# A change to a kernel

A Trainium2 kernel in raw Bass. Each change is traced through the code before it is run; then its result is given, and at the end why.

## The inputs

From the reference program:

~~~python
D_MODEL = 1024
BATCH = 1
SEQ = 512
DEPTH = 1
CHUNK = 64
N_PREV_CHUNKS = 8
BAND = (N_PREV_CHUNKS + 1) * CHUNK
HEAD_DIM = 64
H_A = 8
H_B = 4
V_DIM_B = 2 * HEAD_DIM
W_A = H_A * HEAD_DIM
QK_B = H_B * 2 * HEAD_DIM
W_B = H_B * V_DIM_B
REL_CLIP = 128
N_REL = 2 * REL_CLIP + 1
ROT_DIM = HEAD_DIM // 4
ROPE_THETA = 500000.0
D_FF = 4 * D_MODEL
Q_BLOCK = 128
LN_EPS = 1e-5
RMS_EPS = 1e-5
NEG_INF = -1e30
DEEPNORM_ALPHA = (2.0 * DEPTH) ** 0.25
DEEPNORM_BETA = (8.0 * DEPTH) ** -0.25
N_GATES = 2
IN_COLS = 3 * W_A + 2 * QK_B + W_B + N_GATES * D_MODEL
GDN_HEADS = 4
GDN_HEAD_DIM = 128
GDN_WIDTH = GDN_HEADS * GDN_HEAD_DIM
GDN_CONV = 4
GDN_CHUNK = 64
DIL_HEADS = 8
DIL_HEAD_DIM = 64
DIL_WIDTH = DIL_HEADS * DIL_HEAD_DIM
DIL_PATTERNS = ((128, 1), (512, 4), (2048, 16))
BAND_BLOCK = 128
MIX_WIDTH = GDN_WIDTH + DIL_WIDTH
IN_COLS_2 = 3 * GDN_WIDTH + GDN_WIDTH + 2 * GDN_HEADS + 3 * DIL_WIDTH
D_FF_2 = 2816
FFN_CONV = 3
EPS = 1e-6
_drawn_inputs = setup_inputs
def setup_inputs(seed=0):
    out = dict(first_inputs(seed))
    for name, value in second_inputs(seed + 1).items():
        if name != "x":
            out[name + "_2"] = value
    return out
def setup_inputs(seed=0):
    import zlib
    import numpy as np
    out = dict(_drawn_inputs(seed))
    spreads = {}
    factors = {'b_gate': 5.35,
     'rel_bias': 2.824,
     'lambda_q1': 64.0,
     'lambda_q2': 3.346,
     'lambda_k2': 5.142,
     'subln_g': 3.553,
     'norm1_w_2': 3.73,
     'gdn_norm_w_2': 6.157,
     'norm2_w_2': 10.81,
     'final_norm_w_2': 8.017}
    for name, (base, spread) in spreads.items():
        noise = np.random.default_rng([zlib.crc32(name.encode()), seed]).standard_normal(out[name].shape)
        drawn = base * np.exp(spread * noise) if base else spread * noise
        out[name] = __import__('jax').numpy.asarray(drawn.astype(out[name].dtype))
    for name, factor in factors.items():
        out[name] = (out[name] * factor).astype(out[name].dtype)
    return out
~~~

## The kernel

This version passes the check below. Parts that the changes do not touch are left out, as marked.

~~~python
import math
from contextlib import ExitStack
import numpy as np
import concourse.bass as bass
from concourse import mybir
F32 = mybir.dt.float32
F32R = mybir.dt.float32r
I32 = mybir.dt.int32
ALU = mybir.AluOpType
ACT = mybir.ActivationFunctionType
AX = mybir.AxisListType
S = 512
# ... lines 13 to 53 left out
    mult = ((dist >= 0) & (dist <= 128)).astype(np.float64)
# ... lines 55 to 61 left out
PANELS = [("w_in", i) for u in range(4) for i in (u, 4 + u, 8 + u)]
# ... lines 63 to 66 left out
def ff_order(total, group, ahead):
    seq, done, groups = [], 0, -(-total // group)
# ... lines 69 to 86 left out
PANELS += [qkv_2(11, j) for j in range(3)]
PANELS += [("w_in_2", i) for i in (12, 13, 14, 15)]
PANELS += [("w_o_2", i) for i in range(8)]
for _kind, _i in FF2:
    if _kind == "up":
        PANELS += [("w_up", _i), ("w_up", 22 + _i)]
# ... lines 93 to 98 stand in the diff
LOW_AT = 3
def steps_of(name):
    return {"w_down_end": 6}.get(name, 8)
def k_order(name):
    return (4, 5, 6, 7, 0, 1, 2, 3) if name == "w_o_2" else tuple(range(steps_of(name)))
# ... lines 104 to 108 left out
def order_of_work():
    work, side, later = [], [], []
    st = {"loads": 0, "splits": 0, "lows": 0, "taken": 0, "done": 0}
    def do(*item):
        work.append(item)
# ... lines 114 to 126 left out
    def ready_weights(upto):
        while st["splits"] < min(len(PANELS), upto) and st["splits"] - HL < st["done"]:
            while st["loads"] < min(len(PANELS), st["splits"] + RAW):
                load_weights()
            do("split", st["splits"])
            st["splits"] += 1
    def low_weights(upto=None):
# ... lines 134 to 139 stand in the diff
        ready_weights(n + HL)
        if st["lows"] <= n:
            low_weights()
        st["taken"] += 1
        return n
    def project(name, i, steps=0, flush_at=3, then=None, between=(), low_at=LOW_AT):
# ... lines 146 to 148 left out
        for p, k in enumerate(k_order(name)):
# ... lines 150 to 156 left out
                    do(*item)
            if p < many - 1:
# ... lines 159 to 168 stand in the diff
            do("panel", n)
        many = steps_of(names[0][0])
# ... lines 171 to 261 left out
    first = [take("w_in", i) for i in (0, 4, 8)]
# ... lines 263 to 291 left out
        later.append(lambda u=u: start(side, unit_a, u))
# ... lines 293 to 306 left out
        later.append(lambda u=u: start(side, unit_b, u))
# ... lines 308 to 320 left out
        for half in (range(4), range(4, 8)):
# ... lines 322 to 331 left out
    def residual(name, tag, sums):
        first = project_first([(name, i) for i in range(BEGUN)], 4)
# ... lines 334 to 337 left out
    def layer_norm(norm, high, low):
# ... lines 339 to 351 left out
        for i in range(8):
# ... lines 353 to 363 left out
            if norm == 1:
                do("sum", 2, i)
            if i == 4:
                ready_weights(st["taken"] + HL)
                low_weights()
# ... lines 369 to 378 stand in the diff
                do("down", n)
                if i == 3:
                    do("sum", 1, m)
# ... lines 382 to 490 left out
        later.append(lambda h=h: do("siluend", h))
# ... lines 492 to 494 left out
        for _ in range(7):
# ... lines 496 to 499 left out
        for _ in range(6):
# ... lines 501 to 526 left out
        later.append(lambda h=h: do("siluend", h))
# ... lines 528 to 534 left out
    first = project_first([("w_o_2", i) for i in range(BEGUN)], 0, (
# ... lines 536 to 553 left out
    for kind, i in FF2:
# ... lines 555 to 566 left out
        else:
            if started:
                taps3()
            if i == 2:
                flush()
                first = project_first([("w_down_end", m) for m in range(BEGUN)])
# ... lines 573 to 609 left out
def at(*item):
    return RANK[item]
# ... lines 612 to 654 left out
for _shared, _kinds in SHARED.items():
    _count = 0
    for _item in WORK:
# ... lines 658 to 664 stand in the diff
           "scan1": "C", "scan2": "C", "scano": "Q", "scan2odd": "Q", "gated": "T", "sums2": "S", "rowcopy": "X", "idle": "S"}
SECOND = {"decay2": ("kk", "kq"), "scan2": ("scan2odd",)}
PAIRED = ("inv0", "inva", "invb", "solve", "solvek")
def place_banks():
    rings, bank, before, holds = {"X": (5,), "Q": (7,), "U": (7,)}, {}, {}, {}
    turn = dict.fromkeys("PSTOXQUCDI", 0)
    def place(item):
        ring = RING_OF[item[0]]
        b = rings[ring][turn[ring] % len(rings[ring])]
        turn[ring] += 1
        bank[item] = b
        before[item] = holds.get(b)
# ... lines 677 to 728 left out
GATE_HOMES = (41, 42, 43, 44, 45, 46, 47, 32, 33, 34, 35, 20, 21, 37, 38, 39)
STRIP_B, COS, SIN, ANG, TURN = 36, 37, 38, 39, 40
# ... lines 731 to 736 stand in the diff
DEC, EG, LT, AT, GT = 32, 8, 24, 20, 32
STATE, UU, STRIP_D = 8, 10, 48
# ... lines 739 to 745 stand in the diff
for _name, _n in (("soft", 96), ("freq", 2), ("lam", 8), ("lt", 128), ("sub", 1), ("half", 16), ("warm", 1), ("ss", 32),
                  ("ln", 32), ("rms", 16), ("cw", 48), ("rn", 32), ("ba", 32), ("bet", 16), ("al", 16), ("e1", 16),
# ... lines 748 to 755 left out
    def wait_ge(self, sem, value):
        if value > self.seen.get(sem.name, 0):
            self.e.wait_ge(sem, value)
            self.seen[sem.name] = value
# ... lines 760 to 766 left out
def build(nc, a, out):
    ctx = ExitStack()
# ... lines 769 to 774 stand in the diff
            pass
        Xf = sb("Xf", [128, 12, 512])
        Wraw = sb("Wraw", [128, RAW, 1024])
        Whi = sb("Whi", [128, HL, 1024], F32R)
        Wlo = sb("Wlo", [128, HL, 1024], F32R)
# ... lines 780 to 784 left out
        SG = Signals(nc, ctx)
# ... lines 786 to 790 left out
        def F(i):
            return Fm[:, i, :] if i < XF else Xf[:, i - XF, :]
        def R(i):
# ... lines 794 to 799 stand in the diff
            return sm[:, SM[name] + first:SM[name] + first + n]
        def col(name, i=0):
# ... lines 802 to 814 left out
        def half(r):
# ... lines 816 to 824 left out
        XT, XN = slice(0, 256), slice(256, 512)
# ... lines 826 to 864 left out
        def parts_of(name, i, k):
# ... lines 866 to 872 left out
                return (SG["merged_hi"], at("merge", k)), (SG["merged_lo"], at("mergelow", k))
            if name == "w_ff1":
# ... lines 875 to 881 stand in the diff
                if k < 4:
# ... lines 883 to 886 left out
            j = (8 * (i // 8) if name == "w_down" else 16) + k
            return (SG["hid2_hi"], at("gated2", j)), (SG["hid2_lo"], at("gated2", j))
        def high_part(n, k):
# ... lines 890 to 895 stand in the diff
                for kind in ("plain", "ropein", "gate"):
# ... lines 897 to 900 left out
            if name == "w_o":
# ... lines 902 to 909 stand in the diff
                if i < 16:
                    return SG["zin"], at("silu", i - 12)
                return SG["scaled"], at("scaled", 8 + i % 4, (i - 16) // 4)
            if name == "w_o_2":
# ... lines 914 to 921 stand in the diff
            if j >= 6:
                w.wait_ge(SG["out_p"], j - 5)
            else:
                w.wait_ge(SG["out_v"], j + 1)
# ... lines 926 to 931 stand in the diff
                if PANELS[i[0]][0] == "w_down_end":
                    return [(SG["down2_b"], at("down2b", *i))]
                return [(SG["merge_b"], at("merge", PANELS[i[0]][1]))]
            if kind == "score":
                return [(SG["masked"], at(*item))]
            if kind == "babank":
# ... lines 938 to 999 left out
        def made(u, j):
# ... lines 1001 to 1019 left out
        def affined(norm, j):
            if norm == 0 or j % 2:
                return SG["affine"], at("affine", norm, j)
            return SG["affine_v"], at("affinev", norm, j)
# ... lines 1024 to 1063 left out
        def q_freed(w, u, j):
            if 4 <= u < 8 and j < 2:
                w.wait_ge(SG["scored"], at("score", u - 4, 7))
            if 2 <= u < 8 and j == 2:
                w.wait_ge(SG["vturned"], at("vturn", u - 2))
        def tensor_engine(e):
# ... lines 1070 to 1075 stand in the diff
                if BEFORE[item] is not None:
                    for s, v in let_go(BEFORE[item]):
                        w.wait_ge(s, v)
            for what, *i in WORK:
                if what == "mm":
                    n, k = i
                    name, j = PANELS[n]
                    w.wait_ge(SG["w_hi"], n + 1)
                    w.wait_ge(*low_part(n))
# ... lines 1085 to 1089 left out
                    for part in parts_of(name, j, k):
                        w.wait_ge(*part)
                    b = bank("panelb" if split else "panel", n)
                    hi, lo = (x[:, n % HL, 128 * k:128 * k + 128] for x in (Whi, Wlo))
                    b = b[:, tokens_of(name, j)]
                    xh, xl = (x[:, tokens_of(name, j)] for x in features(name, j, k))
                    order = k_order(name)
                    first = k == order[0] or (split and k == 4)
                    last = k == order[-1]
                    mm(b, lo, xh, first, False)
                    mm(b, hi, xl, False, False)
# ... lines 1101 to 1106 stand in the diff
                        bank_free("panelb", n)
                    hi, lo = (x[:, n % HL, 128 * k:128 * k + 128] for x in (Whi, Wlo))
                    xh, xl = (x[:, LATER] for x in features(*PANELS[n], k))
                    b = bank("panelb", n)[:, LATER]
                    mm(b, lo, xh, k == 0, False)
                    mm(b, hi, xl, False, False)
# ... lines 1113 to 1115 left out
                elif what == "mmhigh":
# ... lines 1117 to 1121 left out
                    high, _ = parts_of(name, j, k)
                    w.wait_ge(*high)
                    hi, lo = (x[:, n % HL, 128 * k:128 * k + 128] for x in (Whi, Wlo))
                    mm(bank("panel", n), hi, features(name, j, k)[0], k == 0, False)
                    w.wait_ge(*((SG["first_lo"], 1) if n == 0 and k < 4 else low_part(n)))
                    mm(bank("panel", n), lo, features(name, j, k)[0], False, False)
                elif what == "mmlow":
                    n, k = i
                    name, j = PANELS[n]
                    _, low = parts_of(name, j, k)
                    w.wait_ge(*low)
                    last = k == steps_of(name) - 1
                    m = mm(bank("panel", n), Whi[:, n % HL, 128 * k:128 * k + 128], features(name, j, k)[1], False, last)
                    if last:
                        m.then_inc(SG["panel"], 1)
                elif what == "vturn":
                    u, = i
                    w.wait_ge(*made(u, 2))
# ... lines 1140 to 1145 left out
                elif what == "score":
# ... lines 1147 to 1149 left out
                    w.wait_ge(*made(u, 0))
                    w.wait_ge(*made(u, 1))
# ... lines 1152 to 1418 left out
                elif what == "gated":
                    h, = i
                    w.wait_ge(*sig("rmsed_g", "rmsn", h))
                    bank_free("gated", h)
                    for _, s in tiles4():
                        m = tr(bank("gated", h)[:, s], F(VTM + h)[:, s])
                    m.then_inc(SG["gated_turned"], 1)
        def scalar_engine(e):
            w = Waits(e)
# ... lines 1428 to 1442 stand in the diff
                    e.dma_start(F(j), a["x"][128 * j:128 * j + 128, :]).then_inc(SG[f"x_landed{j}"], 16)
                elif what == "splitfirst":
                    w.wait_ge(SG["first_landed"], 16)
                    act(Whi[:, 0, 0:512], Wraw[:, 0, 0:512]).then_inc(SG["first_hi"], 1)
                elif what == "xsplit":
                    j, = i
                    w.wait_ge(SG[f"x_landed{j}"], 16)
                    act(R(2 * j), F(j)).then_inc(SG["x_hi"], 1)
# ... lines 1451 to 1462 left out
                elif what == "vturn":
                    u, = i
                    w.wait_ge(SG["vturned"], at("vturn", u))
                    if 4 <= u < 8:
                        w.wait_ge(SG["valued"], at("value", u - 4, 3))
                    if u == 8:
                        w.wait_ge(*sig("baturned", "baturn"))
                    act(F(HOMES[u][3]), bank("vturn", u)).then_inc(SG["vt"], 1)
# ... lines 1471 to 1476 left out
                elif what == "turn":
                    u, j = i
                    n = 128 * (j // 2 + 1)
                    w.wait_ge(SG["turned"], at("turn", u, j))
# ... lines 1481 to 1483 left out
                    act(F(pt_home(u, j))[:, 0:n], bank("turn", u, j)[:, 0:n]).then_inc(SG["pt"], 1)
# ... lines 1485 to 1513 left out
                elif what == "gate":
# ... lines 1515 to 1517 left out
                    w.wait_ge(*sig("half", "halfgate"))
                    if 7 <= j < 11:
                        w.wait_ge(SG["masked"], at("score", 3, 7))
                    if 11 <= j < 13:
                        w.wait_ge(SG["vturned"], at("vturn", 7))
                    if j >= 13:
                        w.wait_ge(SG["roped"], at("rope", panel_of(7, 1)))
                    act(F(GATE_HOMES[j]), b, ACT.Tanh, bias=small("half", j), scale=0.5).then_inc(SG["gate"], 1)
                elif what == "merge":
                    j, = i
                    w.wait_ge(SG["gates_added"], at("merge", j))
                    act(R(2 * j), F(GATE_HOMES[j])).then_inc(SG["merged_hi"], 1)
                elif what == "sum":
# ... lines 1531 to 1535 left out
                    if j == 0:
# ... lines 1537 to 1540 left out
                        act(F(SUM2), sum_src(tag, j), ACT.Square).then_inc(SG["sq"], 1)
                    else:
# ... lines 1543 to 1545 left out
                        cols = sum_cols(tag, j)
                        act(F(SQ + r % 3)[:, cols], sum_src(tag, j)[:, cols], ACT.Square).then_inc(SG["sq"], 1)
# ... lines 1548 to 1551 left out
                elif what == "affine":
# ... lines 1553 to 1555 left out
                    w.wait_ge(SG["y_hi" if norm == 0 else "x2_hi"], j + 1)
                    act(F(j), F(j), ACT.Identity, bias=col(b, j), scale=col(g, j)).then_inc(SG["affine"], 1)
                elif what == "splity":
# ... lines 1559 to 1574 stand in the diff
                    w.wait_ge(*sig("gains", "gains"))
                    act(R(2 * j), F(j), ACT.Identity, bias=small("gains", 8 + j), scale=small("gains", j)).then_inc(SG["x2_hi"], 1)
# ... lines 1577 to 1582 left out
                elif what == "rmsrows" and i[0] != 4:
                    t_, = i
                    of, cols = ("rowcopy", LATER) if t_ == 5 else ("rmsrows", slice(0, 512))
                    w.wait_ge(*sig(of, "rmsrows", t_))
                    act(F({2: R1, 3: R2, 5: R3}[t_])[:, cols], bank(of, t_)[:, cols]).then_inc(SG["a_norm"], 1)
# ... lines 1588 to 1598 left out
                elif what == "tokens2":
# ... lines 1600 to 1603 left out
                    if j < 8:
                        if j > 0:
                            w.wait_ge(SG["sq_rn"], 4 * j)
                        for t, s in tiles4():
                            act(F(27)[:, s], b[:, s], ACT.Square, accum_out=small("rn", 4 * j + t)).then_inc(SG["sq_rn"], 1)
# ... lines 1609 to 1671 left out
                elif what == "sqg":
# ... lines 1673 to 1676 left out
                    for p in range(2):
                        j = 2 * p + s % 2
                        b = (s // 2) % 4
                        act(F(JUNK_D)[:, 256 * (s % 2) + 128 * p:256 * (s % 2) + 128 * p + 128], F(VTM + j)[:, 128 * b:128 * b + 128],
                            ACT.Square, accum_out=small("ss", 8 + 4 * j + b)).then_inc(SG["sq_g"], 1)
# ... lines 1682 to 1691 left out
                elif what == "gated":
                    h, = i
                    if h % 2:
                        w.wait_ge(SG["gatedz"], at("gated", h))
                        for z in (h - 1, h):
                            act(R(gated_home(z)), F(Z[z])).then_inc(SG["gated_hi"], 1)
                elif what == "splitx3":
                    j, = i
                    w.wait_ge(SG["mixed2"], at("mixed2", NTH["w_o_2", j]))
                    act(R(2 * j), F(X2 + j), scale=col("n2", j)).then_inc(SG["x3_hi"], 1)
# ... lines 1702 to 1709 left out
                elif what == "gated2":
                    j, = i
                    g = RANK["conv3", j] - 1
                    w.wait_ge(SG["taps3"], 2 * (g + 1))
# ... lines 1714 to 1720 stand in the diff
                elif what == "final":
                    m, = i
                    w.wait_ge(SG["down2"], at("down2", NTH["w_down_end", m]))
                    x = F(X2 + m)[:, tokens_of("w_down_end", m)]
                    act(x, x, scale=col("nf", m)).then_inc(SG["final"], 1)
                elif what == "finalb":
                    m, = i
                    w.wait_ge(SG["down2_b"], at("down2b", NTH["w_down_end", m]))
                    x = F(X2 + m)[:, LATER]
                    act(x, x, scale=col("nf", m)).then_inc(SG["final_b"], 1)
        def vector_engine(e):
            w = Waits(e)
            steps = [0]
            def tt(o, x, y, op):
                return e.tensor_tensor(o, x, y, op)
            def ts(o, x, s1, op0, s2=None, op1=None):
                if op1 is None:
                    return e.tensor_scalar(o, x, s1, None, op0)
                return e.tensor_scalar(o, x, s1, s2, op0, op1)
            def stt(o, x, s, y, op0, op1):
                return e.scalar_tensor_tensor(out=o, in0=x, scalar=s, in1=y, op0=op0, op1=op1)
            def own(instruction):
                steps[0] += 1
# ... lines 1744 to 1755 stand in the diff
                elif what == "lowfirst":
                    w.wait_ge(SG["first_hi"], 1)
                    tt(Wlo[:, 0, 0:512], Wraw[:, 0, 0:512], Whi[:, 0, 0:512].bitcast(F32), ALU.subtract).then_inc(SG["first_lo"], 1)
                elif what == "xsplit":
                    j, = i
                    w.wait_ge(SG["x_hi"], at("xsplit", j))
                    tt(R(2 * j + 1), F(j), R(2 * j).bitcast(F32), ALU.subtract).then_inc(SG["x_lo"], 1)
# ... lines 1763 to 1824 left out
                    e.tensor_tensor_reduce(p, bank("score", u, j)[:, 0:n], strip[:, 512 - n:512], 1.0, LOW, ALU.add, ALU.max,
                                           mx).then_inc(SG["masked"], 1)
# ... lines 1827 to 1867 left out
                elif what == "feat":
                    u, = i
                    w.wait_ge(SG["feat_hi"], at("feat", u))
                    hi, lo = (x.rearrange("p (r n) -> p r n", n=4) for x in (R(16 + 2 * u), R(17 + 2 * u)))
# ... lines 1872 to 1898 left out
                elif what == "sum":
# ... lines 1900 to 1908 left out
                    if j == 7 and tag < 4:
                        w.wait_ge(SG["sq"], at("sum", tag, 7))
                        w.wait_ge(SG["sum2"], 6 * (tag + 1))
                        tt(F(SUM2), F(SUM2), F(SQ + sq_rank(tag, 7) % 3), ALU.add).then_inc(SG["sum2_last"], 1)
                elif what == "centre":
# ... lines 1914 to 1916 left out
                    w.wait_ge(SG["sq"], at("sum", norm, j))
                    w.wait_ge(*sig("means", "means", norm))
                    tt(F(j), F(j), bank("means", norm), ALU.subtract).then_inc(SG["centred"], 1)
# ... lines 1920 to 1926 left out
                elif what == "lnstat":
# ... lines 1928 to 1930 left out
                    stt(var, bank("lnstat", norm)[:, 0:4], 1e-5, var, ALU.add, ALU.subtract).then_inc(SG["v_norm"], 1)
# ... lines 1932 to 1944 left out
                elif what == "lowy":
                    j, = i
# ... lines 1947 to 1962 stand in the diff
                    b = panel(n)
# ... lines 1964 to 1969 stand in the diff
                        tt(F(m), F(m), b, ALU.add).then_inc(SG["down"], 1)
# ... lines 1971 to 1975 left out
                elif what == "lowx2":
                    j, = i
                    w.wait_ge(*affined(1, j))
                    w.wait_ge(SG["x2_hi"], at("splitx2", j))
                    stt(R(2 * j + 1), F(j), col("n1", j), R(2 * j).bitcast(F32), ALU.mult, ALU.subtract).then_inc(SG["x2_lo"], 1)
                elif what == "wba":
                    w.wait_ge(SG["cg"], 64)
                    b, n1 = F(WBA)[:, 0:256].rearrange("p (k f) -> p k f", k=8), par[:, PCOLS["n1"]:PCOLS["n1"] + 8]
                    tt(b, b, n1.unsqueeze(2).broadcast_to([128, 8, 32]), ALU.mult).then_inc(SG["v_small"], 1)
# ... lines 1985 to 1994 left out
                elif what == "baf":
                    w.wait_ge(SG["betas"], 2)
                    w.wait_ge(*sig("rows", "rmsrows", 2))
                    tt(F(BAF), bank("babank"), F(R1), ALU.mult).then_inc(SG["v_small"], 1)
                elif what == "baturn":
                    w.wait_ge(*sig("baturned", "baturn"))
                    e.tensor_copy(small("ba", 0, 32), bank("baturn")[:, 0:32]).then_inc(SG["v_small"], 1)
# ... lines 2002 to 2111 left out
                elif what == "invb":
# ... lines 2113 to 2117 left out
                    cols = slice(0, 512) if n < 5 else XT
# ... lines 2119 to 2221 left out
                elif what == "gated2":
                    j, = i
                    g = RANK["conv3", j] - 1
                    hi, lo = (R(s) for s in HID2[j % 9])
                    w.wait_ge(SG["hid2_hi"], at("gated2", j))
                    tt(lo, F(C3 + g % 6), hi.bitcast(F32), ALU.subtract).then_inc(SG["hid2_lo"], 1)
                elif what == "down2":
# ... lines 2229 to 2237 left out
                    cols = tokens_of(*PANELS[n])
# ... lines 2239 to 2246 left out
                elif what == "storea":
# ... lines 2248 to 2251 left out
                    tt(x, x, bank("rmsrows", 4)[:, EARLIER], ALU.mult).then_inc(SG["out_a"], 1)
                elif what == "store" and i[0] < 6:
# ... lines 2254 to 2259 left out
                    tt(x, x, bank("rmsrows", 5)[:, LATER], ALU.mult).then_inc(SG["out_v"], 1)
        def pool_engine(e):
            w = Waits(e)
            def tt(o, x, y, op):
                return e.tensor_tensor(o, x, y, op)
# ... lines 2265 to 2267 left out
            for what, *i in WORK:
# ... lines 2269 to 2281 left out
                elif what == "sum":
# ... lines 2283 to 2289 left out
                    if 0 < j < 7:
                        w.wait_ge(SG["sq"], at("sum", tag, j))
                        if j > 1:
# ... lines 2293 to 2298 stand in the diff
                    w.wait_ge(SG["cg"], 64)
                    tt(by_tile(decay_mask(h)), every_tile(cg(G_INC)[:, 0:64], 64), each_column(small("ngc", 4 * h, 4), 64),
                       ALU.add).then_inc(SG["decaymask"], 1)
                elif what == "lower":
# ... lines 2303 to 2307 left out
                    tt(by_tile(inverse(h)[:, XT]), every_tile(cg(G_ID)[:, 0:64], 64), by_tile(F(level_home(h, 0))[:, 0:256]),
                       ALU.subtract).then_inc(SG["xt_first"], 1)
# ... lines 2310 to 2336 left out
                elif what == "store" and i[0] >= 6:
# ... lines 2338 to 2341 left out
                    tt(x, x, F(R3)[:, LATER], ALU.mult).then_inc(SG["out_p"], 1)
        def sync_engine(e):
# ... lines 2344 to 2346 left out
            for what, *i in WORK:
                if what == "load":
                    n, = i
                    name, j = PANELS[n]
                    width = 128 * steps_of(name)
# ... lines 2352 to 2357 stand in the diff
                    else:
                        dma(SG[f"landed{n % RAW}"], Wraw[:, n % RAW, 0:width], a[name][j])
# ... lines 2360 to 2380 left out
                elif what == "strip":
                    u, = i
                    if u >= 2:
                        w.wait_ge(SG["masked"], at("score", u - 2, 7))
                    for m in range(2):
                        dma(SG[f"strip{2 * (u % 2) + m}"], F(32 + 2 * (u % 2) + m), a["relb"][2 * u + m])
                elif what == "subln":
# ... lines 2388 to 2393 stand in the diff
                    dma(SG["cg"], F(WBA)[:, 0:256], a["w_ba"])
                elif what == "splitx2":
                    j, = i
                    w.wait_ge(*affined(1, j))
# ... lines 2398 to 2418 left out
        def _(e):
            sync_engine(e)
        @block.scalar
        def _(e):
            scalar_engine(e)
        @block.vector
        def _(e):
            vector_engine(e)
        @block.gpsimd
        def _(e):
            pool_engine(e)
        @block.tensor
        def _(e):
# ... lines 2432 to 2481 left out
~~~

## The check

Each version is built for the chip and then run in the instruction-level simulator with its race detector on. The run must end, and the outputs must be finite and agree with the reference within bounds. A version can fail by a data race, a semaphore race, a deadlock, NaN or inf, wrong values, a read of memory that it has not written, or a refusal by the build. The simulator fills memory that was never written with NaN and refuses most reads of bytes that still belong to an earlier tile.

## Change 1, to the kernel above

~~~diff
--- before.py
+++ after.py
@@ -93,6 +93,16 @@
     else:
         PANELS += [("w_down" if _i < 2 else "w_down_end", 8 * (_i % 2 if _i < 2 else 0) + m) for m in range(8)]
 NTH = {p: n for n, p in enumerate(PANELS)}
+def doubled(n):
+    name, i = PANELS[n]
+    return name == "w_ff1" and 5 <= i < 31
+PAIRS = [n for n, (_, i) in enumerate(PANELS) if doubled(n) and i % 2 == 1]
+PAIR_NO = {n: r for r, n in enumerate(PAIRS)}
+def pair_of(n):
+    return n - 1 + PANELS[n][1] % 2 if doubled(n) else None
+PRODUCTS = (1, 5, 2, 6, 3, 4, 7)
+def product_end(n, p):
+    return 7 * PAIR_NO[n] + PRODUCTS.index(p) + 1
 RAW = 4
 HL = 4
 BEGUN = 3
@@ -134,6 +144,10 @@
         while st["lows"] < (st["splits"] if upto is None else min(upto, st["splits"])):
             do("low", st["lows"])
             st["lows"] += 1
+    def blocks_of(n, half):
+        do("blocks", n, half)
+        do("blocksplit", n, half)
+        do("blocklow", n, half)
     def take(name, i):
         n = st["taken"]
         assert PANELS[n] == (name, i), (PANELS[n], name, i)
@@ -159,10 +173,55 @@
                 run(side, steps * (p + 1) // many - steps * p // many)
             if p == low_at:
                 low_weights()
+                if n + 2 in PAIRS:
+                    blocks_of(n + 2, 0)
+                if n + 1 in PAIRS:
+                    blocks_of(n + 1, 1)
         if then is not None:
             do(*then)
         run(side, steps - steps * (many - 1) // many)
         return n
+    def seven_up(i, before):
+        n = st["taken"]
+        assert PANELS[n] == ("w_ff1", i) and n in PAIRS
+        ready_weights(n + 2)
+        low_weights(n + 2)
+        st["taken"] += 2
+        follows = n + 2 in PAIRS
+        for bank in ("total", "single", "fifth"):
+            do(bank, n)
+        do("product", n, 1)
+        do("copy", n, 1)
+        do("product", n, 5)
+        do("copy", n, 5)
+        before()
+        ready_weights(n + 3)
+        do("product", n, 2)
+        do("addup", n, 2)
+        low_weights(n + 3)
+        do("product", n, 6)
+        do("copy", n, 6)
+        ready_weights(n + 4)
+        if follows:
+            do("blocks", n + 2, 0)
+            do("blocks", n + 2, 1)
+            do("blocksplit", n + 2, 0)
+        do("product", n, 3)
+        do("addup", n, 3)
+        low_weights(n + 4)
+        if follows:
+            do("blocklow", n + 2, 0)
+        do("relu2", i)
+        do("product", n, 4)
+        do("copy", n, 4)
+        do("product", n, 7)
+        st["done"] = n + 2
+        do("addup", n, 7)
+        do("hidlow", i)
+        if follows:
+            do("blocksplit", n + 2, 1)
+            do("blocklow", n + 2, 1)
+        do("relu2", i + 1)
     def project_first(names, skew=0, between=(), lows=None, apart=False):
         ns = [take(*x) for x in names]
         for n in ns:
@@ -369,10 +428,25 @@
     residual("w_o", "mixed", 0)
     layer_norm(0, "splity", "lowy")
     first = project_first([("w_ff1", i) for i in range(3)], apart=True)
+    do("ring", "P", (3, 7, 1, 2, 4, 0))
+    waiting = []
+    def hidden_lows():
+        while waiting:
+            do("hidlow", waiting.pop())
     for kind, i in FF1:
-        if kind == "up":
+        if kind == "up" and doubled(NTH["w_ff1", i]):
+            if NTH["w_ff1", i] in PAIRS:
+                seven_up(i, hidden_lows)
+                waiting.append(i + 1)
+                if NTH["w_ff1", i] + 2 not in PAIRS:
+                    hidden_lows()
+        elif kind == "up":
             n = first[i] if i < 3 else project("w_ff1", i)
             do("relu2", i)
+            do("hidlow", i)
+            if i == 2:
+                for q in range(4):
+                    do("ysums", q)
         else:
             for m in range(8):
                 n = project("w_ff2", 8 * i + m)
@@ -658,7 +732,7 @@
         for _name in _kinds.get(_item, _kinds.get(_item[0], ())):
             _count += 1
             VALUES[(_name, *_item)] = _shared, _count
-RING_OF = {"panel": "P", "panelb": "P", "score": "S", "babank": "S", "baturn": "S", "vturn": "T", "turn": "T",
+RING_OF = {"total": "P", "single": "P", "fifth": "P", "panel": "P", "panelb": "P", "score": "S", "babank": "S", "baturn": "S", "vturn": "T", "turn": "T",
            "feat": "T", "obank": "O", "vtok": "O", "means": "O", "lnrows": "O", "rmsrows": "O",
            "lnmean": "S", "lnstat": "X", "rmsstat": "X", "tokens2": "U", "turnk": "U", "turnq": "U", "decay1": "D", "kk": "S",
            "kq": "T", "inv0": "D", "inva": "I", "invb": "I", "solve": "I", "solvek": "I",
@@ -731,6 +805,9 @@
 JUNK = 31
 SUM1, SUM2, SQ, SUM1_ALL = 22, 23, 24, 27
 RELU, SQUARE = 28, 31
+BLOCK_HI, BLOCK_LO, BLOCKS, Y_SUMS = 18, 35, 39, 35
+Y_PARTS = (8, 9, 10, 11, 12, 13, 14, 15, 16, 17, 43, 44, 45, 46, 47, 48)
+HID = [(2 * j, 2 * j + 1) for j in range(8)] + [(32, 33)]
 CG, WBA, R1 = 45, 44, 38
 KTM, VTM, QTM, GK, GQ = 0, 4, 8, 12, 16
 CU, CT, BAF = 20, 23, 28
@@ -739,7 +816,6 @@
 Z, ZZ, JUNK_D = (29, 30, 36, 37), (28, 39), 46
 X2 = 12
 U3, C3, R2, R3 = 24, 27, 39, 40
-HID = [(2 * j, 2 * j + 1) for j in range(8)] + [(32, 33)]
 HID2 = [(16 + 2 * j, 17 + 2 * j) for j in range(9)]
 SM = {}
 _at = 0
@@ -769,6 +845,8 @@
     with ctx:
         def sb(name, shape, dt=F32):
             return ctx.enter_context(nc.sbuf_tensor(name, shape, dt))
+        with nc.sbuf_tensor("Er", [128, 49, 512], F32R) as Er:
+            pass
         Fm = sb("Fm", [128, 49, 512])
         Rm = sb("Rm", [128, 22, 512], F32R)
         with nc.sbuf_tensor("Xr", [128, 12, 512], F32R) as Xr:
@@ -794,6 +872,39 @@
             return Rm[:, i, :] if i < 22 else Xr[:, i - 22, :]
         def G(i):
             return Xf[:, i, :]
+        EARLIER, LATER = slice(0, 256), slice(256, 512)
+        def y_part(q, n):
+            return Er[:, Y_PARTS[4 * q + 2 * n], :], Er[:, Y_PARTS[4 * q + 2 * n + 1], :]
+        def moving(q, p):
+            cols = EARLIER if p in (1, 2, 5, 6) else LATER
+            if p in (1, 2, 3):
+                j = q if p == 1 else q + 4
+                return R(16 + 2 * j)[:, cols], R(17 + 2 * j)[:, cols]
+            return tuple(x[:, cols] for x in y_part(q, 0 if p in (5, 7) else 1))
+        def moving_made(q, p):
+            if p in (1, 2, 3):
+                j = q if p == 1 else q + 4
+                return (SG["y_hi"], at("splity", j)), (SG["y_lo"], at("lowy", j))
+            made = 2 * q + (1 if p in (5, 7) else 2)
+            return (SG["y_sum_hi"], made), (SG["y_sum_lo"], made)
+        def two(ap):
+            return ap.rearrange("p n c -> p (n c)")
+        def combined(half):
+            i = 2 * half
+            return (two(Er[:, BLOCK_HI + i:BLOCK_HI + i + 2, :]), two(Er[:, BLOCK_LO + i:BLOCK_LO + i + 2, :]),
+                    two(Fm[:, BLOCKS + i:BLOCKS + i + 2, :]))
+        def stationary(n, p):
+            if p in (1, 2, 4):
+                slot, first = (n % HL, 0 if p == 1 else 512) if p < 3 else ((n + 1) % HL, 512)
+                return tuple(x[:, slot, first:first + 512] for x in (Whi, Wlo))
+            half, first = {5: (0, 0), 6: (0, 512), 3: (1, 0), 7: (1, 512)}[p]
+            return tuple(x[:, first:first + 512] for x in combined(half)[0:2])
+        def copied(n, p):
+            return SG["copied"], 4 * PAIR_NO[n] + (1, 5, 6, 4).index(p) + 1
+        def added(n, p):
+            return SG["added"], 3 * PAIR_NO[n] + (2, 3, 7).index(p) + 1
+        def loaded(n):
+            return SG[f"landed{n % RAW}"], 16 * (n // RAW + 1)
         def bank(*item):
             return banks[BANK[item]][:, :]
         def small(name, first=0, n=1):
@@ -875,7 +986,7 @@
                 return (SG["y_hi"], at("splity", k)), (SG["y_lo"], at("lowy", k))
             if name == "w_ff2":
                 j = 8 * (i // 8) + k
-                return (SG["hid_hi"], at("relu2", j)), (SG["hid_lo"], at("relu2", j))
+                return (SG["hid_hi"], at("relu2", j)), (SG["hid_lo"], at("hidlow", j))
             if name == "w_in_2":
                 return (SG["x2_hi"], at("splitx2", k)), (SG["x2_lo"], at("lowx2", k))
             if name == "w_o_2":
@@ -890,6 +1001,10 @@
             return (SG["first_hi"], 1) if n == 0 and k < 4 else (SG["w_hi"], n + 1)
         def low_part(n):
             return SG["w_lo"], at("low", n)
+        def finished(n):
+            if pair_of(n) is not None:
+                return SG["product"], product_end(pair_of(n), 2 if pair_of(n) == n else 4)
+            return SG["panel"], n + 1 - sum(2 for m in PAIRS if m < n)
         def emptied(n):
             name, i = PANELS[n]
             if name == "w_in":
@@ -902,8 +1017,6 @@
                 return SG["mixed"], at("mixed", n)
             if name == "w_ff1":
                 return SG["relu"], at("relu2", i)
-            if name == "w_ff2":
-                return SG["down"], at("down", n)
             if name == "w_in_2":
                 if i < 12:
                     return SG["convin"], at("convin", CONVS.index(i))
@@ -914,8 +1027,9 @@
                 return SG["mixed2"], at("mixed2", n)
             if name == "w_up":
                 return SG["conv3in"], at("conv3", i)
+            if name == "w_ff2":
+                return SG["down"], at("down", n)
             return SG["down2"], at("down2", n)
-        EARLIER, LATER = slice(0, 256), slice(256, 512)
         def tokens_of(name, j):
             return EARLIER if name == "w_down_end" and j >= 4 else slice(0, 512)
         def store(e, w, j):
@@ -926,6 +1040,12 @@
             e.dma_start(out[128 * j:128 * j + 128, LATER], F(X2 + j)[:, LATER]).then_inc(SG["stored_odd" if j % 2 else "stored"], 16)
         def let_go(item):
             kind, i = item[0], item[1:]
+            if kind == "total":
+                return [added(*i, 7)]
+            if kind == "single":
+                return [added(*i, 2), copied(*i, 4)]
+            if kind == "fifth":
+                return [added(*i, 3)]
             if kind == "panel":
                 return [emptied(*i)]
             if kind == "panelb":
@@ -1070,6 +1190,8 @@
             w = Waits(e)
             def mm(o, l, r, first=True, last=True):
                 return e.matmul(o, l, r, start=first, stop=last)
+            def add(o, l, r, first=False, last=False):
+                return e.matmul(o, l, r, start=first, stop=last, skip_group_check=True)
             def tr(o, x):
                 return e.transpose(o, x, ident)
             def bank_free(*item):
@@ -1101,6 +1223,34 @@
                     m = mm(b, hi, xh, False, last or (name == "w_ab" and k == 3))
                     if last:
                         m.then_inc(SG["panel"], 1)
+                elif what == "product":
+                    n, p = i
+                    r = PAIR_NO[n]
+                    if p in (1, 2, 4):
+                        of = n + 1 if p == 4 else n
+                        w.wait_ge(SG["w_hi"], of + 1)
+                        w.wait_ge(*low_part(of))
+                    else:
+                        w.wait_ge(SG["block_hi"], 2 * r + (1 if p > 4 and p < 7 else 2))
+                        w.wait_ge(SG["block_lo"], 2 * r + (1 if p > 4 and p < 7 else 2))
+                    if p in (1, 2, 5):
+                        bank_free({1: "total", 2: "single", 5: "fifth"}[p], n)
+                    elif p == 4:
+                        w.wait_ge(*added(n, 2))
+                    else:
+                        w.wait_ge(*copied(n, {6: 1, 3: 5, 7: 6}[p]))
+                    o = bank({1: "total", 6: "total", 7: "total", 2: "single", 4: "single", 5: "fifth", 3: "fifth"}[p], n)
+                    o = o[:, LATER if p == 4 else EARLIER]
+                    hi, lo = stationary(n, p)
+                    for k in range(4):
+                        for part in moving_made(k, p):
+                            w.wait_ge(*part)
+                        xh, xl = moving(k, p)
+                        s = slice(128 * k, 128 * k + 128)
+                        add(o, lo[:, s], xh, p in (1, 2, 5) and k == 0)
+                        add(o, hi[:, s], xl)
+                        m = add(o, hi[:, s], xh, False, k == 3)
+                    m.then_inc(SG["product"], 1)
                 elif what == "mmb":
                     n, k = i
                     if k == 0:
@@ -1428,15 +1578,15 @@
             def act(o, x, func=ACT.Copy, **kw):
                 return e.activation(o, x, func, **kw)
             def panel(n):
-                w.wait_ge(SG["panel"], n + 1)
+                w.wait_ge(*finished(n))
                 return bank("panel", n)
             for what, *i in WORK:
                 if what == "split":
                     n, = i
-                    part = slice(512 if n == 0 else 0, 128 * steps_of(PANELS[n][0]))
-                    w.wait_ge(SG[f"landed{n % RAW}"], 16 * (n // RAW + 1))
+                    part = slice(512 if n == 0 or pair_of(n) == n - 1 else 0, 128 * steps_of(PANELS[n][0]))
+                    w.wait_ge(*loaded(n))
                     if n >= HL:
-                        w.wait_ge(SG["panel"], n - HL + 1)
+                        w.wait_ge(*finished(n - HL))
                     act(Whi[:, n % HL, part], Wraw[:, n % RAW, part]).then_inc(SG["w_hi"], 1)
                 elif what == "loadx" and i[0] in (0, 1):
                     j, = i
@@ -1559,16 +1709,46 @@
                     j, = i
                     w.wait_ge(SG["normed"], at("normed", 0, j))
                     act(R(16 + 2 * j), F(j), ACT.Identity, bias=col("ln1_b", j), scale=col("ln1_g", j)).then_inc(SG["y_hi"], 1)
+                elif what == "blocksplit":
+                    n, half_ = i
+                    r = PAIR_NO[n]
+                    w.wait_ge(SG["blocks_p" if half_ else "blocks"], 2 * r + 2)
+                    if r > 0:
+                        w.wait_ge(SG["product"], product_end(PAIRS[r - 1], 7 if half_ else 6))
+                    hi, _, raw = combined(half_)
+                    act(hi, raw).then_inc(SG["block_hi"], 1)
+                elif what == "ysums":
+                    q, = i
+                    for n in range(2):
+                        w.wait_ge(SG["y_sums"], 4 * q + (2 if n == 0 else 4))
+                        act(y_part(q, n)[0], F(Y_SUMS + 2 * q + n)).then_inc(SG["y_sum_hi"], 1)
+                elif what == "copy":
+                    n, p = i
+                    j = PANELS[n][1] + (p in (4, 5))
+                    w.wait_ge(SG["product"], product_end(n, p))
+                    w.wait_ge(SG["squared"], j - 2)
+                    b = bank({1: "total", 6: "total", 5: "fifth", 4: "single"}[p], n)
+                    act(F(RELU + j % 3)[:, EARLIER if p in (1, 4) else LATER], b[:, LATER if p == 4 else EARLIER]).then_inc(SG["copied"], 1)
                 elif what == "relu2":
                     j, = i
-                    b = panel(NTH["w_ff1", j])
+                    n = NTH["w_ff1", j]
+                    f, g = F(RELU + j % 3), F(SQUARE + j % 3)
+                    if doubled(n):
+                        w.wait_ge(*added(pair_of(n), 3 if pair_of(n) == n else 7))
+                        act(f, f, ACT.Relu).then_inc(SG["relu"], 1)
+                    else:
+                        b = panel(n)
+                        if j >= 3:
+                            w.wait_ge(SG["squared"], j - 2)
+                        act(f, b, ACT.Relu).then_inc(SG["relu"], 1)
+                    w.wait_ge(SG["relu"], j + 1)
                     if j >= 3:
-                        w.wait_ge(SG["squared"], j - 2)
-                    act(F(RELU + j % 3), b, ACT.Relu).then_inc(SG["relu"], 1)
+                        w.wait_ge(SG["hid_lo"], j - 2)
+                    act(g, f, ACT.Square).then_inc(SG["squared"], 1)
                     w.wait_ge(SG["squared"], j + 1)
                     if j >= 9:
-                        w.wait_ge(SG["panel"], NTH["w_ff2", 8 * ((j - 9) // 8) + 7] + 1)
-                    act(R(HID[j % 9][0]), F(SQUARE + j % 3)).then_inc(SG["hid_hi"], 1)
+                        w.wait_ge(*finished(NTH["w_ff2", 8 * ((j - 9) // 8) + 7]))
+                    act(R(HID[j % 9][0]), g).then_inc(SG["hid_hi"], 1)
                 elif what == "splitx2":
                     j, = i
                     w.wait_ge(SG["normed"], at("normed", 1, j))
@@ -1714,7 +1894,7 @@
                     act(F(C3 + g % 6), F(C3 + g % 6), ACT.Silu).then_inc(SG["silu"], 1)
                     w.wait_ge(SG["hidden2"], at("gated2", j))
                     if j >= 9:
-                        w.wait_ge(SG["panel"], NTH["w_down", 8 * ((j - 9) // 8) + 7] + 1)
+                        w.wait_ge(*finished(NTH["w_down", 8 * ((j - 9) // 8) + 7]))
                     act(R(HID2[j % 9][0]), F(C3 + g % 6)).then_inc(SG["hid2_hi"], 1)
                 elif what == "store" and i[0] % 2:
                     store(e, w, *i)
@@ -1744,12 +1924,12 @@
                 instruction.then_inc(SG["v_step"], 1)
                 w.wait_ge(SG["v_step"], steps[0])
             def panel(n, item="panel"):
-                w.wait_ge(SG["panel"], n + 1)
+                w.wait_ge(*finished(n))
                 return bank(item, n)
             for what, *i in WORK:
                 if what == "low":
                     n, = i
-                    part = slice(512 if n == 0 else 0, 128 * steps_of(PANELS[n][0]))
+                    part = slice(512 if n == 0 or pair_of(n) == n - 1 else 0, 128 * steps_of(PANELS[n][0]))
                     w.wait_ge(SG["w_hi"], n + 1)
                     hi, lo = (x[:, n % HL, part] for x in (Whi, Wlo))
                     tt(lo, Wraw[:, n % RAW, part], hi.bitcast(F32), ALU.subtract).then_inc(SG["w_lo"], 1)
@@ -1947,16 +2127,51 @@
                     w.wait_ge(*affined(0, j))
                     w.wait_ge(SG["y_hi"], at("splity", j))
                     tt(R(17 + 2 * j), F(j), R(16 + 2 * j).bitcast(F32), ALU.subtract).then_inc(SG["y_lo"], 1)
-                elif what == "relu2":
-                    j, = i
-                    w.wait_ge(SG["relu"], at("relu2", j))
-                    if j >= 3:
-                        w.wait_ge(SG["hid_hi"], j - 2)
-                    f = F(SQUARE + j % 3)
-                    tt(f, F(RELU + j % 3), F(RELU + j % 3), ALU.mult).then_inc(SG["squared"], 1)
+                elif what == "blocks" and i[1] == 0:
+                    n, _ = i
+                    r = PAIR_NO[n]
+                    s1, s2 = F(BLOCKS), F(BLOCKS + 1)
+                    if r > 0:
+                        w.wait_ge(SG["block_lo"], 2 * r - 1)
+                        w.wait_ge(SG["blocks_p"], 2 * r)
+                    else:
+                        w.wait_ge(SG["y_sum_lo"], 8)
+                    w.wait_ge(*loaded(n))
+                    w.wait_ge(*loaded(n + 1))
+                    tt(s1, Wraw[:, (n + 1) % RAW, 0:512], Wraw[:, (n + 1) % RAW, 512:1024], ALU.add).then_inc(SG["blocks"], 1)
+                    w.wait_ge(SG["blocks"], 2 * r + 1)
+                    tt(s2, s1, Wraw[:, n % RAW, 0:512], ALU.subtract).then_inc(SG["blocks"], 1)
+                elif what == "blocklow":
+                    n, half_ = i
+                    w.wait_ge(SG["block_hi"], 2 * PAIR_NO[n] + half_ + 1)
+                    w.wait_ge(SG["y_sum_lo"], 8)
+                    hi, lo, raw = combined(half_)
+                    tt(lo, raw, hi.bitcast(F32), ALU.subtract).then_inc(SG["block_lo"], 1)
+                elif what == "ysums":
+                    q, = i
+                    for n in range(2):
+                        w.wait_ge(SG["y_sum_hi"], 2 * q + n + 1)
+                        hi, lo = y_part(q, n)
+                        tt(lo, F(Y_SUMS + 2 * q + n), hi.bitcast(F32), ALU.subtract).then_inc(SG["y_sum_lo"], 1)
+                elif what == "hidlow":
+                    j, = i
                     w.wait_ge(SG["hid_hi"], j + 1)
-                    hi, lo = (R(s) for s in HID[j % 9])
-                    tt(lo, f, hi.bitcast(F32), ALU.subtract).then_inc(SG["hid_lo"], 1)
+                    hi, lo = (R(t) for t in HID[j % 9])
+                    tt(lo, F(SQUARE + j % 3), hi.bitcast(F32), ALU.subtract).then_inc(SG["hid_lo"], 1)
+                elif what == "addup":
+                    n, p = i
+                    j = PANELS[n][1] + (p == 7)
+                    f = F(RELU + j % 3)
+                    w.wait_ge(SG["product"], product_end(n, p))
+                    w.wait_ge(*copied(n, {2: 1, 3: 6, 7: 4}[p]))
+                    if p == 7:
+                        x = f.rearrange("p (n c) -> p n c", n=2)
+                        b = bank("total", n)[:, EARLIER].unsqueeze(1).broadcast_to([128, 2, 256])
+                    elif p == 2:
+                        x, b = f[:, EARLIER], bank("single", n)[:, EARLIER]
+                    else:
+                        x, b = f[:, LATER], bank("fifth", n)[:, EARLIER]
+                    tt(x, x, b, ALU.add).then_inc(SG["added"], 1)
                 elif what == "down":
                     n, = i
                     g, m = PANELS[n][1] // 8, PANELS[n][1] % 8
@@ -1964,6 +2179,7 @@
                     if g == 0:
                         w.wait_ge(SG["y_hi"], m + 1)
                         w.wait_ge(SG["y_lo"], m + 1)
+                        w.wait_ge(SG["y_sums"], 16)
                         stt(F(m), F(m), ALPHA, b, ALU.mult, ALU.add).then_inc(SG["down"], 1)
                     else:
                         w.wait_ge(SG["down"], at("down", NTH["w_ff2", 8 * g - 8 + m]))
@@ -2293,6 +2509,28 @@
                             w.wait_ge(SG["sum2"], sum2_count(tag, j) - 1)
                         cols = sum_cols(tag, j)
                         tt(F(SUM2)[:, cols], F(SUM2)[:, cols], F(SQ + sq_rank(tag, j) % 3)[:, cols], ALU.add).then_inc(SG["sum2"], 1)
+                elif what == "ysums":
+                    q, = i
+                    f, b = F(q), F(q + 4)
+                    sums, more = F(Y_SUMS + 2 * q), F(Y_SUMS + 2 * q + 1)
+                    w.wait_ge(*affined(0, q + 4))
+                    tt(sums[:, EARLIER], f[:, LATER], f[:, EARLIER], ALU.subtract).then_inc(SG["y_sums"], 1)
+                    tt(sums[:, LATER], b[:, LATER], f[:, LATER], ALU.subtract).then_inc(SG["y_sums"], 1)
+                    w.wait_ge(SG["y_sums"], 4 * q + 1)
+                    tt(more[:, EARLIER], b[:, LATER], sums[:, EARLIER], ALU.subtract).then_inc(SG["y_sums"], 1)
+                    w.wait_ge(SG["y_sums"], 4 * q + 3)
+                    tt(more[:, LATER], b[:, EARLIER], more[:, EARLIER], ALU.subtract).then_inc(SG["y_sums"], 1)
+                elif what == "blocks" and i[1] == 1:
+                    n, _ = i
+                    r = PAIR_NO[n]
+                    s2, s4, s3 = (F(BLOCKS + j) for j in (1, 2, 3))
+                    if r > 0:
+                        w.wait_ge(SG["block_lo"], 2 * r)
+                    w.wait_ge(SG["blocks"], 2 * r + 2)
+                    w.wait_ge(*loaded(n))
+                    w.wait_ge(*loaded(n + 1))
+                    tt(s3, Wraw[:, n % RAW, 0:512], Wraw[:, (n + 1) % RAW, 0:512], ALU.subtract).then_inc(SG["blocks_p"], 1)
+                    tt(s4, Wraw[:, n % RAW, 512:1024], s2, ALU.subtract).then_inc(SG["blocks_p"], 1)
                 elif what == "decaymask":
                     h, = i
                     w.wait_ge(*sig("kend_arg", "gates2", 5))
@@ -2352,6 +2590,9 @@
                     if n >= RAW:
                         w.wait_ge(SG["w_hi"], n - RAW + 1)
                         w.wait_ge(*low_part(n - RAW))
+                        if pair_of(n - RAW) is not None:
+                            w.wait_ge(SG["blocks"], 2 * PAIR_NO[pair_of(n - RAW)] + 2)
+                            w.wait_ge(SG["blocks_p"], 2 * PAIR_NO[pair_of(n - RAW)] + 2)
                     if n == 0:
                         dma(SG["first_landed"], Wraw[:, 0, 0:512], a[name][j][:, 0:512])
                         dma(SG["landed0"], Wraw[:, 0, 512:width], a[name][j][:, 512:width])
@@ -2388,6 +2629,7 @@
                     dma(SG["strip_bd"], F(STRIP_B), a["strips"][:, 0:512])
                 elif what == "gdnconsts":
                     w.wait_ge(SG["gates_added"], at("merge", 7))
+                    w.wait_ge(SG["product"], product_end(PAIRS[-1], 7))
                     for t in range(3):
                         width = min(512, N_G * 128 - 512 * t)
                         dma(SG["cg"], F(CG + t)[:, 0:width], a["cg"][:, 512 * t:512 * t + width])
~~~

### Trace

1. The hunks, in order.
- `doubled`, `PAIRS`, `pair_of`, `product_end`: `w_ff1` panels 5 to 30 form 13 pairs of seven products each.
- `blocks_of`, its calls in `project`, and `seven_up`: the new work order.
- FF1 loop: ring `P` becomes (3,7,1,2,4,0); `hidlow` and `ysums` are new; `RING_OF` gains `total`, `single`, `fifth`.
- Slots: `Er` 18-21, 35-38 and `Y_PARTS` (8-17, 43-48); `Fm` 35-42. `Er` is opened and closed just before `Fm`, as `Xr` is before `Xf`.
- Helpers, `finished` and `let_go`; ten new semaphore names.
- Tensor `product`; scalar `blocksplit`, `ysums`, `copy`, `relu2`; vector `blocks` 0, `blocklow`, `ysums`, `hidlow`, `addup`; pool `ysums`, `blocks` 1.
- Sync: extra waits on `load` and `gdnconsts`.

2. Is the algebra right? Call A11, A12 the halves of panel n, A21, A22 those of n+1, B11/B12 the EARLIER/LATER halves of `F(q)`, and B21/B22 those of `F(q+4)`.
- Weights: `s1`=A21+A22, `s2`=s1−A11, `s3`=A11−A21, `s4`=A12−s2. `stationary` maps 5→slot 39 (s1), 6→40 (s2), 3→41 (s4), 7→42 (s3).
- Features: `sums` holds T1=B12−B11 and T3=B22−B12; `more` holds T2=B22−T1 and B21−T2. `moving` gives 5→T1, 7→T3, 6→T2, 4→B21−T2, 3→B22.
- Results: C11=P1+P2; C12=(P1+P6)+(P5+P3); C21=P4+(P1+P6+P7); C22=P5+(P1+P6+P7). Expanding C22: A11B11 + s2T2 + s3T3 + s1T1 leaves A21B12+A22B22. The `copy` targets (1→j EARLIER, 6→j LATER, 5→j+1 LATER, 4→j+1 EARLIER) match these sums.

3. Does product 4, issued with no start flag, add onto stale PSUM? The Trainium skill, "PSUM — Partial Sum Buffer", states that a first matmul clears the written-bits of the whole bank, and that a later matmul overwrites where the bit is clear. Product 2 starts `single` on EARLIER, which clears LATER too; product 4's first `add` overwrites and the next eleven accumulate. Products 6, 7 and 3 land on columns whose bits are set, so they add, as step 2 needs.

4. Can two engines meet in one bank? Pair r=0, `product` counts 1 to 7 in the order 1,5,2,6,3,4,7.
- `total`: copy 1 (product≥1), product 6 waits `copied` 1, copy 6 (product≥4), product 7 waits `copied` 3, `addup` 7 (product≥7).
- `fifth`: product 3 waits `copied` 2.
- `single`: product 4 waits `added` 1; copy 4 waits product≥6.
- `let_go` returns the last reader of each bank. For r=12 the same waits carry offsets 84, 48 and 36. Each hand-over has a wait.

5. Are the `RELU` and `SQUARE` slots safe? For i=5, copy 1 writes F(30) after `squared`≥3, which is the square of j=2, the slot's last reader. Copy 5 writes F(28) after `squared`≥4 (j=3). Both squares stand earlier on the scalar queue, so the waits can be met. `addup` 7 waits `copied` 4r+4, which covers copies 5 and 4. `relu2` waits `added` 3r+2 or 3r+3. The square waits `hid_lo`≥j−2, and `hidlow` j−3 itself waited `hid_hi`≥j−2, so the removed vector wait on `hid_hi` is replaced. `hidlow` runs 4, 5, 6 (through `before()`), 7, 8, in order, so its count is j+1. For j=31, `squared`≥29 frees F(29).

6. Do the block buffers overlap in time with the y sums? `Y_SUMS` fills F(35..42). For r=0, vector `blocks` waits `y_sum_lo`≥8 before writing F(39), F(40); the pool waits `blocks`≥2 before F(41), F(42); `blocklow` waits `y_sum_lo`≥8 before `Er` 35-38. `y_sum_lo` follows `y_sum_hi`, so the scalar reads are over as well. For r=1, half 0 waits `block_lo`≥1 and `blocks_p`≥2 (the read of `s2`), and half 1 waits `block_lo`≥2. `blocksplit` waits product 6 or 7 of the pair before, the last readers of each half. Products wait `block_hi`/`block_lo` 2r+1 (5, 6) or 2r+2 (3, 7), the order in which the halves are made.

7. Is every new read written under its own name? Matmuls read `Er` slots written through `y_part` and `combined`; `raw` is read from `Fm` 39-42, written through `F`. The pool reads `F(q)`, `F(q+4)` after `affine` reaches q+4, and `down` with g=0 overwrites them only after `y_sums`≥16. The pool touches SBUF only, each core on its own partitions, and its dependent steps wait 4q+1 and 4q+3. The second panel of a pair is split from column 512, and only product 4 reads it, at `first`=512.

8. Weight slots. `finished(n)` is product 2 for the first panel and product 4 for the second, their last readers of `Whi`/`Wlo`. Outside pairs the `panel` count drops by two per earlier pair, since products do not increment it. Load m waits for `blocks` and `blocks_p` 2r+2 of panel m−4, so `Wraw` survives until it is combined. Can that wait close a cycle? In `seven_up(n)`, `blocks` n+2 needs loads n+2 and n+3, which wait only on pair n−2; the blocked load is n+6, and its split comes after. In `project(pair−2)` and `project(pair−1)` splits reach pair+2, while the blocked load is pair+4. No cycle forms from these lines.

9. Pairing. `seven_up` takes two panels at once, so it needs i and i+1 adjacent in `PANELS`. `ff_order` is left out; nine `HID` slots and the wait on `(j - 9) // 8` fit down groups after j=8, 16 and 24, all even, which ends a pair.

10. Places whose deciding lines are left out: the position of `gdnconsts` in the work list (its new wait for product 91 blocks the sync queue), the load of `STRIP_D` (slot 48, now in `Y_PARTS`), the handling of `ring`, and how `Signals` allots ten more semaphores. `Er` adds no space, being closed before `Fm` opens.

11. Weighing. No printed line yields a race, a cycle or a wrong sum. The remaining risks sit in the unseen lines of step 10: a deadlock on the sync queue first, then a clobbered slot 48, then a refusal over semaphores. The riskiest new access is product 4 into `single[:, LATER]` without a start flag; `w.wait_ge(*added(n, 2))` orders it against the vector read, and product 2's start clears its bits. The version is expected to pass.

Verdict before the run: it passes the check (chance of passing: 70 in 100).

### Result

The version passed the check. It also gave the right result on a Trainium2 chip.

## Why change 1 passed

A near version failed with a data race:

~~~text
PsumBankConflict: PSUM bank conflict (core 0): PE WRITE(bank2) and the earlier DVE READ(bank2) both use PSUM bank 2, partitions 0-31, and nothing orders them: the earlier instruction is DVE instruction #533 and engine PE is only synchronized with DVE instructions through #531.
Prior Instruction I-4143 : DVE TensorTensor wait:S[s_copied]>=1 out=[dt.float32@Fm_set+15360:[[25088, 128], [1, 256]]] in=[dt.float32@Fm_set+15360:[[25088, 128], [1, 256]], dt.float32@bank2_set:[[512, 128], [1, 256]]] op=AluOpType.add  update:S[s_added]++1
[cut]
~~~

From that version to this one:

~~~diff
--- before.py
+++ after.py
@@ -1236,5 +1236,7 @@
                     if p in (1, 2, 5):
                         bank_free({1: "total", 2: "single", 5: "fifth"}[p], n)
-                    elif p != 4:
+                    elif p == 4:
+                        w.wait_ge(*added(n, 2))
+                    else:
                         w.wait_ge(*copied(n, {6: 1, 3: 5, 7: 6}[p]))
                     o = bank({1: "total", 6: "total", 7: "total", 2: "single", 4: "single", 5: "fifth", 3: "fifth"}[p], n)
~~~

The weakest place is the bank `single`, which products 2 and 4 share. Product 2 writes `single[:, EARLIER]`, the vector engine reads those columns in `addup` 2, and product 4 then writes `single[:, LATER]`. The columns are disjoint, but the Trainium skill, "PSUM — Partial Sum Buffer", states that two engines on one bank and quadrant collide whatever addresses they touch. The line that keeps it right is `w.wait_ge(*added(n, 2))` under `elif p == 4`.

The near version had `elif p != 4`, so product 4 had no wait on the reader. The message names a DVE add that waits `s_copied>=1`, reads 256 columns of bank 2 from column 0 and increments `s_added`. Its SBUF offset 15360 is 30 × 512, the slot `F(RELU + 5 % 3)`, so it is `addup` 2 of the first pair. The line for the PE write is cut from the message; the next PE write into `single` after product 2 is product 4's first `add`, and product 4 is the only product whose waits the diff changes. PE was synchronized only through DVE #531, which precedes that read, #533. Product 3 waits only on `copied` and the block and feature semaphores, which do not cover it.

Product 4 has no start flag. It overwrites because product 2's first matmul cleared the written-bits of the whole bank. The chip run confirms the values; a collision on the chip for the near version is not run.

The trace in hindsight. Steps 4 and 11 decided it: they named product 4 into `single[:, LATER]` as the riskiest access and `added(n, 2)` as the closing wait, the line the near version lacked. Step 3 supplied the written-bit rule. Step 9 rested on the left-out `ff_order` and guessed down groups after j=8, 16 and 24; the pass settles that the assertion in `seven_up` holds, not those positions. Step 8's cycle argument leaned partly on the left-out `load_weights`. The doubts of step 10 (`gdnconsts` order, `STRIP_D` in slot 48, `ring`, ten more semaphores) rested on left-out lines, and the pass settles them.

To carry over. When a change packs two matmul groups into different columns of one PSUM bank and another engine reads the earlier group's columns between the two, check that the later group is ordered after that read, as by a wait on the semaphore of the engine that reads, since the collision rule goes by bank and quadrant. Check also that the earlier group's start flag has cleared the bits that the later group overwrites.
